# A change to a kernel

A Trainium2 kernel in Tile. Each change is traced through the code before it is run; then its result is given, and at the end why.

## The inputs

From the reference program:

~~~python
D_MODEL = 1024
BATCH = 1
SEQ = 512
DEPTH = 2
CTX_LEN = 256
GRID_W = 64
N_MOD = 6
RMS_EPS = 1e-6
NEG_INF = -1e30
D_POOL = D_MODEL // 2
POOL_WINDOWS = (2, 4, 8, 16)
D_POOL_GROUP = D_POOL // len(POOL_WINDOWS)
NA_HEAD_DIM = 64
D_NA = D_MODEL - D_POOL
NA_HEADS = D_NA // NA_HEAD_DIM
WIN_R = 8
WIN_C = 16
D_IN_EVEN = D_POOL + 3 * D_NA
RW_HEAD = 64
RW_HEADS = D_MODEL // RW_HEAD
DECAY_LORA = 64
AAA_LORA = 64
GATE_LORA = 128
GN_EPS = 64e-5
D_FF = 4 * D_MODEL
DEPTH_2 = 1
MLA_HEADS = 8
MLA_NOPE = 64
MLA_ROPE = 32
MLA_V = 64
MLA_Q_LORA = 512
MLA_KV_LORA = 256
DIL_HEADS = 8
DIL_HEAD_DIM = 64
DIL_PATTERNS = ((128, 1), (512, 4), (2048, 16))
DIL_WIDTH = DIL_HEADS * DIL_HEAD_DIM
MIX_WIDTH = MLA_HEADS * MLA_V + DIL_WIDTH
IN_COLS = MLA_Q_LORA + MLA_KV_LORA + MLA_ROPE + 3 * DIL_WIDTH
D_FF_2 = 2816
CONV_WIDTH = 3
ROPE_THETA = 10000.0
EPS = 1e-6
Q_BLOCK = 128
NEG_INF_2 = -1e30
_drawn_inputs = setup_inputs
def setup_inputs(seed=0):
    out = dict(first_inputs(seed))
    for name, value in second_inputs(seed + 1).items():
        if name != "x":
            out[name + "_2"] = value
    return out
def setup_inputs(seed=0):
    import zlib
    import numpy as np
    out = dict(_drawn_inputs(seed))
    spreads = {}
    factors = {'ev_rpb': 8.0,
     'rw_w1': 8.0,
     'rw_w2': 8.0,
     'rw_a0': 4.463,
     'rw_a1': 5.624,
     'rw_a2': 5.61,
     'rw_kk': 3.672,
     'rw_lnb': 8.0,
     'b_ada_2': 3.474,
     'g_mix_norm_2': 8.0,
     'g_q_lat_2': 8.0,
     'g_kv_lat_2': 8.0,
     'g_mla_q_nope_2': 8.0,
     'g_mla_q_pe_2': 8.0,
     'g_mla_k_nope_2': 8.0,
     'g_mla_k_pe_2': 8.0,
     'g_dil_q_2': 8.0,
     'g_dil_k_2': 8.0,
     'g_ffn_norm_2': 4.488,
     'b_conv_2': 8.0}
    for name, (base, spread) in spreads.items():
        noise = np.random.default_rng([zlib.crc32(name.encode()), seed]).standard_normal(out[name].shape)
        drawn = base * np.exp(spread * noise) if base else spread * noise
        out[name] = jnp.asarray(drawn.astype(out[name].dtype))
    for name, factor in factors.items():
        out[name] = (out[name] * factor).astype(out[name].dtype)
    return out
~~~

## The kernel

This version passes the check below. Parts that the changes do not touch are left out, as marked.

~~~python
import itertools
import math
from contextlib import ExitStack
import numpy as np
import concourse.bass as bass
import concourse.tile as tile
from concourse import mybir
F32 = mybir.dt.float32
F32R = mybir.dt.float32r
BF16 = mybir.dt.bfloat16
I32 = mybir.dt.int32
AF = mybir.ActivationFunctionType
ALU = mybir.AluOpType
AX = mybir.AxisListType
PSUM = bass.MemoryType.PSUM
DRAM = bass.MemoryType.DRAM
NX, NC_, D = 512, 256, 1024
NT = NX + NC_
NEG = -1e30
WSTART = (0, 8, 24, 32)
CH = 64
# ... lines 22 to 29 left out
def _colv(v):
    return np.ascontiguousarray(np.asarray(v, np.float32).reshape(-1, 128).T)
COLS = {}
def _cols_layout():
    names = [
# ... lines 35 to 41 stand in the diff
    o = 0
    for n, k in names:
        COLS[n] = (o, k)
        o += k
    return o
NCOLS = _cols_layout()
CST = {}
def _consts():
    parts = {}
# ... lines 51 to 69 left out
    parts["mdil"] = np.where(n > 0, np.log(np.maximum(n, 1)), NEG)
    s = np.arange(64)
    strict = (s[:, None] < s[None, :]).astype(float)
# ... lines 73 to 79 stand in the diff
    d32 = np.power(f32(10000.0), (f32(-2.0) * np.arange(16, dtype=f32) / f32(32)).astype(f32)).astype(f32)
    parts["invf"] = np.broadcast_to(np.concatenate([d64, d32]), (128, 48))
    o = 0
    cols = []
    for k, v in parts.items():
# ... lines 85 to 90 left out
def _na_index():
    idx = np.full((4, 128, 256), 15 * 31)
    for b in range(4):
        for r in range(8):
            for cl in range(16):
                c = 16 * b + cl
                cs = min(max(c - 8, 0), 48)
# ... lines 98 to 103 left out
def prep(inp):
# ... lines 105 to 108 left out
    cols = np.zeros((128, NCOLS), np.float32)
    def put(name, arr):
        o, n = COLS[name]
        assert arr.shape == (128, n), (name, arr.shape)
        cols[:, o:o + n] = arr
    put("c", _colv(g["c"]))
    put("cc", _colv(g["c_ctx"]))
    put("c2", _colv(g["c_2"]))
    put("adab0", _colv(g["ada_b"][0]))
    put("adab1", _colv(g["ada_b"][1]))
    put("adab2", _colv(g["b_ada_2"][0]))
# ... lines 120 to 132 stand in the diff
    put("gql", _colv(g["g_q_lat_2"]))
    put("gkl", _colv(g["g_kv_lat_2"]))
    one = np.ones(64, np.float32)
    put("gq", np.concatenate([g["g_mla_q_nope_2"][0], one])[:, None])
    put("gk", np.concatenate([g["g_mla_k_nope_2"][0], one])[:, None])
# ... lines 138 to 149 left out
    for i in range(2):
        a[f"w1_{i}"] = _units(g["mlp_w1"][i], 8, 256)
        w2 = g["mlp_w2"][i].reshape(8, 4, 128, 2, 512).transpose(0, 3, 2, 1, 4)
        a[f"w2_{i}"] = np.ascontiguousarray(w2).reshape(16, 128, 2048)
    rpb = g["ev_rpb"][0].reshape(8, 465)
    rpb = np.concatenate([rpb, np.full((8, 1), NEG, np.float32)], 1)
    a["nab"] = np.ascontiguousarray(rpb[:, _na_index()].transpose(1, 2, 0, 3)).reshape(4, 128, 8 * 256)
    for n in ("wr", "wk", "wv", "wo"):
# ... lines 158 to 169 stand in the diff
    a["wkpe"] = _units(win[:, 768:800], 8, 32)
    a["wqb"] = _units(g["w_q_b_2"][0], 4, 384)
    wkv = g["w_kv_b_2"][0].reshape(256, 8, 128)
    a["wkb"] = _units(np.ascontiguousarray(wkv[:, :, :64]).reshape(256, 512), 2, 512)
    a["wvb"] = _units(np.ascontiguousarray(wkv[:, :, 64:]).reshape(256, 512), 2, 512)
# ... lines 175 to 185 left out
            self.t[g] = [pool.tile([128, kb, n], F32R, name=f"{tag}_{g}{p}", tag=f"{tag}_{g}{p}") for p in ("hi", "lo")]
# ... lines 187 to 189 left out
        return [self.t[g[0]][p][:, k, g[3] % NX:g[3] % NX + g[2]] for p in (0, 1)]
class Scan:
    def __init__(self, prog):
# ... lines 193 to 219 stand in the diff
        self.side[q] = side
        return q
    def const(self, name):
        o, n = CST[name]
        t = self.cp.tile([128, n], F32, name="c_" + name)
        self.nc.sync.dma_start(t, self.p.i["cst"][:, o:o + n])
# ... lines 226 to 236 stand in the diff
    def interleave(self, work, steps, first=0):
        for k, i in enumerate(work):
            g = steps[first + k * (len(steps) - first) // len(work)]
            self.p.tc.add_manual_dep(i, g.name, mybir.DependencyInfo(mybir.DependencyClass.NoSync, mybir.DependencyReason.DATA), reason="interleave")
    def drop(self, q):
        q.release()
        self.pools.remove(q)
    def release(self, side):
        for q in [q for q in reversed(self.pools) if self.side[q] == side]:
            self.drop(q)
# ... lines 247 to 350 stand in the diff
            t = tmp[:, :(31 - s) * s].rearrange("p (a b) -> p a b", b=s)
# ... lines 352 to 358 stand in the diff
        for q in range(4):
# ... lines 360 to 448 stand in the diff
        nc.vector.tensor_scalar(v, Y[:, :8], 64e-5, None, ALU.add)
# ... lines 450 to 462 stand in the diff
        nc.vector.tensor_tensor(y, y, g, ALU.mult)
        nc.sync.dma_start(self.p.zd[rows, :], y)
class Prog:
    def __init__(self, tc, ins, out, dbg=None, stages=(0, 1, 2)):
        self.tc, self.nc, self.i, self.out, self.dbg = tc, tc.nc, ins, out, dbg
        self.stages = stages
        self.side = None
    def tap(self, name, ap):
        if self.dbg is not None and name in self.dbg:
            self.nc.sync.dma_start(self.dbg[name], ap)
    def col(self, name, j=0, n=1):
        o, k = COLS[name]
        return self.cols[:, o + j:o + j + n]
    def cst(self, name):
        o, n = CST[name]
        return self.cstt[:, o:o + n]
    def pt(self, tag, shape=(128, 512)):
        return self.psp[tag].tile(list(shape), F32, name=tag, tag=tag)
    def wload(self, src, n, queue=None):
# ... lines 482 to 484 left out
    def wsplit(self, src, n=2048, eng=None):
        nc = self.nc
        raw = self.wload(src, n)
        hi = self.wsp.tile([128, 2048], F32R, name="wh", tag="wh")
        lo = self.wsp.tile([128, 2048], F32R, name="wl", tag="wl")
        nc.scalar.copy(hi[:, :n], raw[:, :n])
        (eng or nc.vector).tensor_tensor(lo[:, :n], raw[:, :n], hi[:, :n], ALU.subtract)
        return hi, lo
    def mm3(self, out, lhs, rhs, first=True, last=True):
        mm = self.nc.tensor.matmul
        mm(out, lhs[0], rhs[0], start=first, stop=False)
        mm(out, lhs[0], rhs[1], start=False, stop=False)
        return mm(out, lhs[1], rhs[0], start=False, stop=last)
# ... lines 498 to 518 left out
        rb = rb or self.tmp.tile([128, 4, 128], F32, name="rb", tag="t")
# ... lines 520 to 523 left out
            nc.tensor.matmul(bc[:, tt * 128:(tt + 1) * 128], rb[:, tt, :], self.cst("ident"), start=True, stop=True)
# ... lines 525 to 534 left out
        ps = self.pt(f"s{g}")
# ... lines 536 to 539 left out
                nc.tensor.matmul(ps[:, :256], self.cst("one").to_broadcast([128, 128]), sq, start=i == 0, stop=i == len(blocks) - 1)
# ... lines 541 to 555 left out
            nc.tensor.transpose(ps[:, 256 + tt * 128:384 + tt * 128], acc[:, tt * 128:(tt + 1) * 128], self.cst("ident"))
# ... lines 557 to 560 left out
        return self.bcast(r, 256, ps, rb=self.gt(g).rearrange("p (t k) -> p t k", t=2))
    def modulate(self, blocks, g, bc, acol, scol, hi, lo, f32=None):
# ... lines 563 to 620 left out
        ps = self.pt(self.adatag)
        for v in range(nv):
            for m in range(2):
                nc.tensor.transpose(ps[:, (m * nv + v) * 128:(m * nv + v + 1) * 128], acc[v][:, m * 128:(m + 1) * 128], self.cst("ident"))
# ... lines 625 to 654 left out
        sums = {}
# ... lines 656 to 673 left out
    def run(self):
        tc, nc = self.tc, self.nc
        with ExitStack() as ctx:
            E = ctx.enter_context
            self.const = E(tc.tile_pool(name="const", bufs=1))
# ... lines 679 to 684 left out
            self.cols = c.tile([128, NCOLS], F32, name="cols")
            nc.sync.dma_start(self.cols, self.i["cols"])
            n = sum(CST["inve"])
            self.cstt = c.tile([128, n], F32, name="cst")
# ... lines 689 to 700 left out
        self.xp = self.tc.alloc_tile_pool(name=self.uniq("xp"), bufs=1, side="right")
# ... lines 702 to 708 left out
    def psum_swap(self, old, **bufs):
        for t in reversed(old):
            self.psp.pop(t).release()
        for t, b in bufs.items():
            self.psp[t] = self.tc.alloc_tile_pool(name="ps_" + t, bufs=b, space=PSUM)
# ... lines 714 to 787 left out
        def products():
            for u, g in [(u, g) for u in range(2) for g in groups] + self.pair_order(2, fine):
                _, v, n, o = g
                if u not in w:
                    w[u] = self.wsplit(self.i[wname][u])
                for m in range(2):
                    ps = self.pt("mm")
                    for k in range(8):
                        s = slice(k * 256 + m * 128, k * 256 + (m + 1) * 128)
                        self.mm3(ps[:, :n], (w[u][0][:, s], w[u][1][:, s]), cat(k, g), k == 0, k == 7)
                    nc.scalar.copy(y[:, u * 2 + m, o:o + n], ps[:, :n])
                if u == 3:
                    yield g
# ... lines 801 to 883 left out
    def even_mixer(self, act, ap, kv, h):
        tc, nc = self.tc, self.nc
        vd = self.dram.tile([NX, 512], F32, name="v_rows")
# ... lines 887 to 910 left out
        self.side = self.ada_vec("ada0", "adab0", self.vecs01(), range(8, 20), self.mod[0])
        with ExitStack() as ctx:
            E = ctx.enter_context
# ... lines 914 to 999 left out
        ps = self.pt("st")
        nc.tensor.matmul(ps[:, :n], poolw[:, gi * 128:(gi + 1) * 128], t[:, :n], start=True, stop=True)
        nc.scalar.activation(po[:, gi, o:o + n], ps[:, :n], AF.Copy, scale=self.col("psc", gi))
    def attend(self, p2, qt, b, qP, kT, vd, vctx, chi, clo):
        nc = self.nc
        O = self.pt("st")
# ... lines 1006 to 1049 left out
        else:
            dst = lambda t: t[:, :, :NX].rearrange("p k (r b c) -> p k r b c", r=8, b=4)[:, :, :, b, :]
            src = O.rearrange("p (k r c) -> p k r c", k=4, r=8)
        self.split_sb(dst(chi), dst(clo), src)
    def pv(self, pool, out, es, vs):
# ... lines 1055 to 1060 left out
                nc.tensor.transpose(pt[:, i * 128:(i + 1) * 128], e[:, i * 128:(i + 1) * 128], self.cst("ident"))
# ... lines 1062 to 1064 left out
        for i in range(n):
            for hh in range(2):
                bi = nc.tensor.matmul(out[hh * 64:(hh + 1) * 64], vs[hh][i], pTs[hh][:, i * 128:(i + 1) * 128], start=i == 0, stop=i == n - 1)
        return bi
# ... lines 1069 to 1079 stand in the diff
        scan.rest()
# ... lines 1081 to 1090 stand in the diff
        for u in range(4):
            nc.sync.dma_start(w[u], self.i["wo"][u])
        scan.rest(z[:, 7, :])
# ... lines 1094 to 1098 left out
        for m in range(8):
            for n in range(2):
                ps, o = self.pt("a"), slice(n * 256, n * 256 + 256)
                for k in range(early):
                    bi = nc.tensor.matmul(ps[:, :256], wcol(m, k), z[:, k, o], start=k == 0, stop=k == early - 1)
# ... lines 1104 to 1107 left out
        self.psum(mm=4, s0=1, s1=1, s2=1, b=1)
        self.adatag = "b"
        self.xp = tc.alloc_tile_pool(name="xp", bufs=1)
# ... lines 1111 to 1123 left out
        with ExitStack() as ctx:
            E = ctx.enter_context
# ... lines 1126 to 1134 left out
    def features(self, A1, bcs, xd):
# ... lines 1136 to 1138 left out
        mp, p2, hp, xxp = pool("l1m", 1), pool("l1f", 2), pool("l1h", 1), pool("l1x", 1)
# ... lines 1140 to 1150 left out
        parts = (("c", 0, NC_), ("x", 0, 255), ("x", 255, 257))
# ... lines 1152 to 1164 left out
        lp = pool("l1l", 1)
        self.tmp = pool("tmp", 3)
        self.psum(mm=4, st=3, a=1)
# ... lines 1168 to 1178 left out
        both, xo = self.groups(), (("x", 0, NX, 0),)
# ... lines 1180 to 1186 left out
        def evac_dir(dst, ps, o, n, func):
            nc.scalar.activation(dst[0:64, o:o + n], ps[0:64, :n], func)
            nc.scalar.activation(dst[64:128, o:o + n][:, ::-1], ps[64:128, :n], func)
        def split(t, n):
            hi, lo = (lp.tile([128, NT], F32R, name=k, tag=k, bufs=2) for k in ("lr_hi", "lr_lo"))
            self.split_sb(hi[:, :n], lo[:, :n], t[:, :n])
# ... lines 1193 to 1209 stand in the diff
        def gates(t):
            hi, lo = t
            w = self.wsplit(self.i["g2w"], 1024)
# ... lines 1213 to 1220 left out
        pss = [(self.pt("mm"), self.pt("mm")) for _ in both_lora]
# ... lines 1222 to 1224 left out
        ts = []
        for (_, _, func), ps in zip(both_lora, pss):
            t = p2.tile([128, NT], F32, name="lr", tag="rev")
# ... lines 1228 to 1253 stand in the diff
                if u:
                    w = self.wsplit(self.i[wname][u])
                for ms in ((0, 1),) if u == 0 else ((0,), (1,)):
                    pss = [[self.pt("mm") for g in groups] for m in ms]
# ... lines 1258 to 1264 left out
        def evac_k(b, pss):
            t = p2.tile([128, NT], F32, name="kblk", tag="kblk")
            kk = p2.tile([128, NT], F32, name="kkblk", tag="kkblk")
            kc = self.col("kk", b)
            ss = self.pt("st")
            for i, (ps, o, n) in enumerate(((pss[0], 0, NC_), (pss[1], NC_, NX))):
                nc.scalar.copy(t[:, o:o + n], ps[:, :n])
                sq = self.tmp.tile([128, 512], F32, name="sq", tag="t")
                nc.scalar.activation(sq[:, :n], ps[:, :n], AF.Square, scale=kc)
                for tt in range(n // 128):
                    c = (o // 128 + tt) * 2
                    nc.tensor.matmul(ss[:, c:c + 2], sq[:, tt * 128:(tt + 1) * 128], self.cst("sel1"), start=True, stop=True)
            v = self.small.tile([128, 12], F32, name="kkv", tag="kkv")
            nc.vector.tensor_scalar(v, ss[:, :12], 1e-24, None, ALU.max)
            r = self.rsqrt_small(v, 12)
# ... lines 1280 to 1292 stand in the diff
        nc.sync.dma_start(flip, self.i["cst"][:, o:o + n])
        def values(first):
            w, act = first
            later = lambda: None
            for u in range(4):
                if u:
                    w = self.wsplit(self.i["wv"][u])
                cs = slice(u * 256, (u + 1) * 256)
                pairs = ((NX, 0), (0, NC_), (256, NC_ + 256))
                pss = [self.pt("mm") for _ in pairs]
# ... lines 1303 to 1314 left out
                    vt = p2.tile([128, NT], F32, name="vt", tag="kblk")[:, :512]
# ... lines 1316 to 1345 left out
        scan = Scan(self)
# ... lines 1347 to 1351 left out
    def dense(self, ps, n, w, stride, off, act, o=0):
        hi, lo = act
# ... lines 1354 to 1385 left out
        for name, o, c0, half in (("qd", 0, 0, 32), ("kd", 64, 0, 32), ("q", 128, 32, 16), ("k", 160, 32, 16)):
# ... lines 1387 to 1401 left out
        sq = t2.tile([128, 512], F32, name="sq", tag="sq")[:, :h * c].rearrange("p (h c) -> p h c", h=h)
# ... lines 1403 to 1417 left out
    def stage2(self, bcs):
# ... lines 1419 to 1421 left out
        with ExitStack() as ctx:
            E = ctx.enter_context
# ... lines 1424 to 1433 left out
            t2 = ctx1.enter_context(tc.tile_pool(name="s2t", bufs=2))
            y2 = ctx1.enter_context(tc.tile_pool(name="s2y", bufs=4))
            small, self.small = self.small, ctx1.enter_context(tc.tile_pool(name="s2small", bufs=3))
            with ExitStack() as ctx2:
                E2 = ctx2.enter_context
                h1 = E2(tc.tile_pool(name="s2h", bufs=1))
# ... lines 1440 to 1473 left out
                        nc.tensor.transpose(ps[:, tt * 32:(tt + 1) * 32], kp[:, tt * 128:(tt + 1) * 128], self.cst("ident")[0:32, 0:32])
# ... lines 1475 to 1511 left out
                    def turn(u=u, ys=ys):
                        for m in range(2):
                            ps = self.pt("t")
                            for tt in range(4):
                                nc.tensor.transpose(ps[:, tt * 128:(tt + 1) * 128], ys[tt // 2][:, tt % 2 * 256 + m * 128:tt % 2 * 256 + (m + 1) * 128],
                                                    self.cst("ident"))
                            b = (u - 3) % 2 * 2 + m
                            if u < 5:
                                nc.scalar.activation(QD[:, b], ps, AF.Copy, scale=0.125)
                            else:
                                nc.scalar.copy(KD[:, b], ps)
# ... lines 1523 to 1531 left out
                        nc.tensor.transpose(ps[0:96, tt * 128:(tt + 1) * 128], ys[tt][:, h], self.cst("ident"))
# ... lines 1533 to 1620 left out
        self.psum(mm=6, s0=1, s1=1)
# ... lines 1622 to 1699 left out
    ins = {k: nc.dram_tensor(f"in_{k}_dram", v.shape, mybir.dt.from_np(v.dtype), kind="ExternalInput").ap() for k, v in arrays.items()}
# ... lines 1701 to 1706 left out
~~~

## The check

Each version is built for the chip and then run in the instruction-level simulator with its race detector on. The run must end, and the outputs must be finite and agree with the reference within bounds. A version can fail by a data race, a semaphore race, a deadlock, NaN or inf, wrong values, a read of memory that it has not written, or a refusal by the build. The simulator fills memory that was never written with NaN and refuses most reads of bytes that still belong to an earlier tile. Tile gives a tile its slot at its first write; tiles of one tag take their slots in the order in which the code first writes them, while other ready work may be reordered; a deadlock over slots is found when the kernel is built. The race detector takes semaphore waits and drains, with what follows from them, as order. Queue order serves between TensorE's matmuls and transposes, except in the row-tile case below; on another engine it does not order a compute instruction's write after an earlier compute instruction's read, whatever the distance. It also counts as data races, when nothing orders them, two engines on one PSUM bank and 32-partition quadrant, reads included; two matmuls from different row tiles of one tiling mode into one bank and quadrant; and two Pool instructions in which different Q7 cores both read or both write the same 16 partitions, the cores being counted from each operand's start partition. A wait on an engine's compute instruction covers its earlier compute instructions. Most reads of SBUF or PSUM bytes last written under another tensor's name are refused, padding included.

## Change 1, to the kernel above

~~~diff
--- before.py
+++ after.py
@@ -35,7 +35,7 @@
         ("c", 8), ("cc", 8), ("c2", 8),
         ("adab0", 48), ("adab1", 48), ("adab2", 48),
         ("ng", 64), ("psc", 4), ("mu", 48),
-        ("w0", 16), ("a0", 16), ("kk", 8), ("ka", 16), ("rk", 16), ("lng", 8), ("lnb", 8),
+        ("w0", 16), ("a0", 16), ("kk", 8), ("ka", 8), ("rk", 8), ("lng", 8), ("lnb", 8),
         ("gmix", 8), ("gql", 4), ("gkl", 2), ("gq", 1), ("gk", 1), ("gffn", 8),
         ("conv", 132), ("bconv", 44),
     ]
@@ -73,7 +73,7 @@
     incl = (s[:, None] <= s[None, :]).astype(float)
     blk = np.concatenate([strict, incl], 1)
     parts["mscan"] = np.concatenate([blk, blk], 0)
-    parts["mdiag"] = np.tile(strict[:32, :32], (4, 1))
+    parts["bdiag"] = np.kron(np.eye(2), np.ones((64, 64)))
     parts["flip"] = np.eye(128)[::-1]
     f32 = np.float32
     d64 = np.power(f32(10000.0), (f32(-2.0) * np.arange(32, dtype=f32) / f32(64)).astype(f32)).astype(f32)
@@ -120,13 +120,11 @@
     put("ng", _colv(g["norm_g"]))
     put("psc", _colv(g["ev_pool_scale"]))
     put("mu", _colv(g["rw_mu"]))
-    dj = lambda v: np.ascontiguousarray(v.reshape(2, 16, 64).transpose(0, 2, 1).reshape(128, 16))
-    dup = lambda v: np.concatenate([v.reshape(16, 64).T] * 2, 0)
-    put("w0", dj(g["rw_w0"][0]))
-    put("a0", dj(g["rw_a0"][0]))
+    put("w0", _colv(g["rw_w0"]))
+    put("a0", _colv(g["rw_a0"]))
     put("kk", _colv(g["rw_kk"]))
-    put("ka", dup(g["rw_ka"]))
-    put("rk", dup(g["rw_rk"]))
+    put("ka", _colv(g["rw_ka"]))
+    put("rk", _colv(g["rw_rk"]))
     put("lng", _colv(g["rw_lng"]))
     put("lnb", _colv(g["rw_lnb"]))
     put("gmix", _colv(g["g_mix_norm_2"]))
@@ -158,12 +156,8 @@
         a[n] = _units(g["rw_" + n][0], 8, 256)
     lora = np.concatenate([g["rw_w1"][0, 0], g["rw_w1"][0, 1], g["rw_a1"][0, 0], g["rw_a1"][0, 1], g["rw_g1"][0]], 1)
     a["lora1"] = _units(lora, 8, 128)
-    for n, key in (("w2bd", "rw_w2"), ("a2bd", "rw_a2")):
-        bd = np.zeros((128, 16, 128), np.float32)
-        w = g[key][0].reshape(2, 64, 16, 64)
-        bd[:64, :, :64] = w[0]
-        bd[64:, :, 64:] = w[1]
-        a[n] = bd.reshape(128, 2048)
+    for n in ("w2", "a2"):
+        a["rw" + n] = np.ascontiguousarray(g["rw_" + n][0]).reshape(128, 1024)
     a["g2w"] = np.ascontiguousarray(g["rw_g2"][0])
     win = g["w_in_2"][0]
     a["win2"] = _units(np.concatenate([win[:, :768], win[:, 800:]], 1), 8, 256)
@@ -193,27 +187,27 @@
         self.p, self.nc = prog, prog.nc
         nc = self.nc
         self.pools, self.side = [], {}
-        self.cp = self.cp0 = self.pool("sc_c", 1, "right")
+        self.cp = self.pool("sc_c", 1, "right")
         self.sp = self.pool("sc_s", 1, "right")
-        self.hp, self.lp = {0: self.pool("sc_h0", 1, "right")}, {True: self.pool("sc_l0", 1, "right")}
+        self.hp = {0: self.pool("sc_h0", 1, "right")}
         self.fp = self.pool("sc_f", 1, "right")
-        self.mscan, self.mdiag = self.const("mscan"), self.const("mdiag")
+        self.mscan, self.bdiag = self.const("mscan"), self.const("bdiag")
         self.mreset = self.cp.tile([128, NT], BF16, name="mreset")
         nc.vector.memset(self.mreset, 1.0)
         nc.vector.memset(self.mreset[:, ::CH], 0.0)
-        self.P = self.cp.tile([128, 2, NT // CH, 1 + CH], F32, name="P")
-        nc.gpsimd.memset(self.P, 0.0)
-        for d in range(2):
-            nc.vector.memset(self.P[d * 64:d * 64 + 64, d, :, 0:1], 1.0)
-        self.al = self.cp.tile([128, 2, 16], F32, name="al")
-        self.be = self.cp.tile([128, 2, 16], F32, name="be")
-        ka = prog.col("ka", 0, 16)
-        for slot in range(2):
-            rb, rk = (slice(0, 64), slice(64, 128)) if slot == 0 else (slice(64, 128), slice(0, 64))
-            nc.vector.memset(self.al[rb, slot, :], -0.5)
-            nc.vector.memset(self.be[rb, slot, :], -0.5)
-            nc.vector.tensor_scalar(self.al[rk, slot, :], ka[rk], 0.5, None, ALU.mult)
-            nc.vector.tensor_scalar(self.be[rk, slot, :], ka[rk], -0.5, 1.0, ALU.mult, ALU.add)
+        self.P, self.Ld = {}, {}
+        self.fixed(0)
+        self.al = self.cp.tile([128, 8], F32, name="al")
+        self.be = self.cp.tile([128, 8], F32, name="be")
+        ka = prog.col("ka", 0, 8)
+        nc.vector.tensor_scalar(self.al, ka, 0.5, None, ALU.mult)
+        nc.vector.tensor_scalar(self.be, ka, -0.5, 1.0, ALU.mult, ALU.add)
+    def fixed(self, i):
+        nc = self.nc
+        P = self.P[i] = self.cp.tile([128, 2, NT // CH, 1 + CH], F32, name=f"P{i}")
+        nc.vector.memset(P[:, :, :, 0:1], 1.0)
+        Ld = self.Ld[i] = self.cp.tile([128, 32, 32], F32, name=f"Ld{i}")
+        nc.gpsimd.memset(Ld[:, 24:, :], 0.0)
     def pool(self, name, bufs, side="left"):
         q = self.p.tc.alloc_tile_pool(name=name, bufs=bufs, side=side)
         self.pools.append(q)
@@ -226,11 +220,12 @@
         return t
     def late(self):
         nc = self.nc
-        self.p.psum_swap(("mm", "v"), b0=1, b1=1, y=2)
+        self.p.psum_swap(("mm", "v"), u=2, z=1, y=1)
         self.cp = self.pool("sc_c1", 1)
-        self.tmp, self.zp = self.pool("tmp", 3), self.pool("sc_z", 2)
-        self.lp[False] = self.pool("sc_l1", 1)
-        self.hp[1], self.hp[2] = self.pool("sc_h1", 1), self.pool("sc_h2", 1)
+        self.tmp, self.zp = self.pool("tmp", 3), self.pool("sc_z", 3)
+        self.vp, self.xp = self.pool("sc_v", 2), self.pool("sc_x", 1)
+        self.hp[1] = self.pool("sc_h1", 1)
+        self.fixed(1)
         self.T = self.cp.tile([128, 24, 64], F32, name="T")
         for q in (0, 2):
             nc.gpsimd.memset(self.T[q * 32:q * 32 + 32, :, 32:64], 0.0)
@@ -247,104 +242,94 @@
     def front(self, blk):
         nc = self.nc
         C0 = math.exp(-0.5)
-        NP = NT // CH
+        NP, NPC = NT // CH, NC_ // CH
         ident = self.p.cst("ident")
-        rows = slice(blk * 128, (blk + 1) * 128)
-        fp, P, al, be = self.fp, self.P, self.al, self.be
-        Ld = self.lp[blk % 2 == 0].tile([128, 32, 64], F32, name="Ld", tag="Ld")
-        nc.gpsimd.memset(Ld[:, 24:, :], 0.0)
-        vb = fp.tile([128, NX], F32, name="vb", tag="vb")
+        fp, hp, P, Ld = self.fp, self.hp[blk % 2], self.P[blk % 2], self.Ld[blk % 2]
         dr = (slice(0, 64), slice(64, 128))
-        PC = self.cp0.tile([128, 2, NP], F32, name="PC", tag="PC", bufs=4)
-        heads = []
-        def products(g, hd, Gs, bk):
-            p0, na, G = g * 4, 4 if g else 2, Gs[g]
-            nc_ = 8 // na
-            mask = self.mscan.rearrange("p (a t) -> p a t", a=2)
-            for c0 in range(0, 4, nc_):
-                cs = slice(c0, c0 + nc_)
-                ps = self.p.pt("a").rearrange("p (c a t) -> p c a t", c=nc_, a=na)
-                for c in range(nc_):
-                    nc.tensor.matmul(ps[:, c], bk[g][:, c0 + c].rearrange("p a t -> p (a t)"), G[:, :na, c0 + c, :], start=True, stop=True)
-                for d in range(2):
-                    o = dr[1 - d]
-                    nc.vector.tensor_tensor(G[o, d, cs], ps[o, :, d, :], mask[o, 0:1].to_broadcast([64, nc_, CH]), ALU.mult)
-                    a, us = d * 64, slice(hd * NP + p0 + c0, hd * NP + p0 + c0 + nc_)
-                    nc.scalar.copy(Ld[a:a + 32, us, :], ps[a:a + 32, :, d, :])
-                    nc.scalar.copy(Ld[a + 32:a + 64, us, 0:32], ps[a + 32:a + 64, :, d, 32:64])
-                if g:
-                    nc.vector.tensor_tensor(G[:, 6:8, cs].rearrange("p d c t -> p c d t"), ps[:, :, 2:4, :],
-                                            mask[:, 1:2].unsqueeze(1).to_broadcast([128, nc_, 2, CH]), ALU.mult)
-        def turn(g, Gs, bk):
-            pt = self.p.pt("a")
-            for c in range(4):
-                nc.tensor.transpose(pt[:, c * 128:(c + 1) * 128], bk[g][:, c].rearrange("p a t -> p (a t)"), ident)
-            b = 4 if g else 2
-            nc.scalar.copy(Gs[g][:, b:b + 2].rearrange("p d c k -> p c d k"), pt.rearrange("p (c d k) -> p c d k", c=4, d=2))
-        for hd in range(2):
-            h = blk * 2 + hd
-            def load(name, n, src):
-                t = fp.tile([128, n], F32, name=name, tag=name)
-                nc.sync.dma_start(t, src[h])
-                return t
-            base0, base1, rd = load("base0", NT, self.p.b0), load("base1", NT, self.p.b1), load("rdup", NX, self.p.rd)
-            s, ta = load("sg", NT, self.p.sd), load("ta", NT, self.p.td)
+        v3 = lambda t: t.rearrange("p (c t) -> p c t", t=CH)
+        def load(name, n, src, bufs=None):
+            t = fp.tile([128, n], F32, name=name, tag=name, bufs=bufs)
+            nc.sync.dma_start(t, src)
+            return t
+        k, kk, r = load("kin", NT, self.p.kd[blk]), load("kkin", NT, self.p.kkd[blk]), load("rin", NX, self.p.rd[blk])
+        order = (lambda t: ((slice(0, NT), t),),
+                 lambda t: ((slice(0, NC_), t[:, NC_ - 1::-1]), (slice(NC_, NT), t[:, :NC_ - 1:-1])))
+        brk = hp.tile([128, 128], F32, name="brk")
+        nc.gpsimd.tensor_scalar(brk, self.bdiag, self.p.col("rk", blk), None, ALU.mult)
+        bon = self.p.pt("a")
+        TW, A = [], []
+        for d in range(2):
+            s, ta = load("sg", NT, self.p.sd[blk, d]), load("ta", NT, self.p.td[blk, d])
             cs = fp.tile([128, NT], F32, name="cs", tag="cs")
-            v3 = lambda t: t.rearrange("p (c t) -> p c t", t=CH)
             nc.vector.tensor_tensor_scan(cs, self.mreset, s, 0.0, ALU.mult, ALU.add)
-            for d in range(2):
-                nc.scalar.activation(P[dr[d], d, :, 1:], v3(cs)[dr[d]], AF.Exp, scale=-C0)
-                nc.vector.tensor_copy(PC[dr[d], hd, :], P[dr[d], d, :, CH])
+            nc.scalar.activation(P[:, d, :, 1:], v3(cs), AF.Exp, scale=-C0)
             nc.scalar.activation(cs, cs, AF.Exp, scale=C0)
-            f0 = fp.tile([128, NT], F32, name="f0", tag="sg")
-            nc.scalar.activation(f0, ta, AF.Identity, scale=al[:, 0, h:h + 1], bias=be[:, 0, h:h + 1])
-            nc.scalar.activation(ta, ta, AF.Identity, scale=al[:, 1, h:h + 1], bias=be[:, 1, h:h + 1])
-            nc.vector.tensor_tensor(f0, f0, base0, ALU.mult)
-            nc.vector.tensor_tensor(ta, ta, base1, ALU.mult)
-            bk = []
+            bk = fp.tile([128, NP, 3, CH], F32, name="bk", tag="bk", bufs=2)
+            f = bk[:, :, 1, :]
+            nc.scalar.activation(f, v3(ta), AF.Identity, scale=self.al[:, blk:blk + 1], bias=self.be[:, blk:blk + 1])
+            for o, t in order[d](kk):
+                nc.vector.scalar_tensor_tensor(ta[:, o], ta[:, o], 1.0, t, ALU.add, ALU.mult)
+            for o, t in order[d](k):
+                c = slice(o.start // CH, o.stop // CH)
+                nc.vector.tensor_tensor(f[:, c], f[:, c], v3(t), ALU.mult)
+            pr = fp.tile([128, NX], F32, name="prod", tag="sg")
+            nc.vector.tensor_tensor(v3(pr), v3(r if d == 0 else r[:, ::-1]), f[:, NPC:], ALU.mult)
+            nc.tensor.matmul(bon, brk, pr if d == 0 else pr[:, ::-1], start=d == 0, stop=d == 1)
+            nc.vector.tensor_tensor(bk[:, :, 0, :], v3(ta), v3(cs), ALU.mult)
+            nc.vector.tensor_tensor(f, f, v3(cs), ALU.mult)
+            nc.scalar.copy(bk[dr[1], :, 2, :], bk[dr[1], :, 0, :])
+            ac, al = hp.tile([128, NPC, 1, CH], F32, name=f"ac{d}"), hp.tile([128, NP - NPC, 2, CH], F32, name=f"al{d}")
+            ks = (kk[:, :NC_], kk[:, NC_:]) if d == 0 else (kk[:, NC_ - 1::-1], kk[:, :NC_ - 1:-1])
+            for t, x, ps in ((ac, ks[0], slice(0, NPC)), (al, ks[1], slice(NPC, NP))):
+                nc.vector.scalar_tensor_tensor(t[:, :, 0, :], v3(x), -0.5, P[:, d, ps, :CH], ALU.mult, ALU.mult)
+            nc.vector.tensor_tensor(al[:, :, 1, :], v3(r if d == 0 else r[:, ::-1]), P[:, d, NPC:, 1:], ALU.mult)
+            tw = [hp.tile([128, 8 if i else 4, 2, 3 if i else 2, CH], F32, name=f"tw{d}{i}") for i in range(2)]
+            side = lambda h, c: bk[dr[h], c, h:h + 2, :].rearrange("p a t -> p (a t)")
             for g in range(3):
-                t = fp.tile([128, 4, 2, CH], F32, name="bk", tag="bk", bufs=4)
-                gs = slice(g * 4, g * 4 + 4)
-                nc.vector.tensor_tensor(t[:, :, 0, :], v3(f0)[:, gs], v3(cs)[:, gs], ALU.mult)
-                nc.vector.tensor_tensor(t[:, :, 1, :], v3(ta)[:, gs], v3(cs)[:, gs], ALU.mult)
-                bk.append(t)
-            Gs = []
-            for g in range(3):
-                G = self.hp[blk % 3].tile([128, 8 if g else 4, 4, CH], F32, name="G", tag=f"G{g > 0}", bufs=4 if g else 2)
-                gs = slice(g * 256, (g + 1) * 256)
-                for d, kk in enumerate((base0, base1)):
-                    nc.vector.tensor_tensor(G[:, d], v3(kk[:, gs]), P[:, d, g * 4:(g + 1) * 4, :CH], ALU.mult)
-                if g:
-                    r = v3(rd[:, (g - 1) * 256:g * 256]).unsqueeze(1).to_broadcast([128, 2, 4, CH])
-                    nc.vector.tensor_tensor(G[:, 2:4], r, P[:, :, g * 4:(g + 1) * 4, 1:], ALU.mult)
-                Gs.append(G)
-            pr = fp.tile([128, NX], F32, name="prod", tag="cs")
-            nc.vector.tensor_tensor(pr[0:64, :], rd[0:64, :], ta[0:64, NC_:], ALU.mult)
-            nc.vector.tensor_tensor(pr[64:128, :][:, ::-1], rd[64:128, :], f0[64:128, NC_:], ALU.mult)
-            bon = self.p.pt("a")
-            vr = slice(hd * 64, hd * 64 + 64)
-            nc.tensor.matmul(bon[vr, :], self.p.col("rk", h).to_broadcast([128, 64]), pr, start=True, stop=True)
-            nc.scalar.copy(vb[vr, :], bon[vr, :])
-            heads.append(Gs)
-            for g in range(4):
-                if g < 3:
-                    products(g, hd, Gs, bk)
-                if g:
-                    turn(g - 1, Gs, bk)
-        nc.sync.dma_start(self.p.bd[rows, :], vb)
-        self.now = blk, heads, Ld, PC
+                na, t = (2, tw[1][:, g * 4 - 4:g * 4]) if g else (1, tw[0])
+                pss = [self.p.pt("a")[:, :4 * na * CH].rearrange("p (c a t) -> p c a t", c=4, a=na) for h in range(2)]
+                for c in range(4):
+                    for h in range(2):
+                        rhs = al[dr[h], (g - 1) * 4 + c] if g else ac[dr[h], c]
+                        nc.tensor.matmul(pss[h][:, c], side(h, g * 4 + c), rhs.rearrange("p a t -> p (a t)"), start=True, stop=True)
+                for h in range(2):
+                    mask = self.mscan.rearrange("p (a t) -> p a t", a=2)[:, :na].unsqueeze(1).to_broadcast([128, 4, na, CH])
+                    nc.vector.tensor_tensor(t[:, :, h, :na, :], pss[h], mask, ALU.mult)
+                if g == 1:
+                    continue
+                n, c0 = (8, 4) if g else (4, 0)
+                pts = [self.p.pt("a") for h in range(2)]
+                for c in range(n):
+                    for h in range(2):
+                        nc.tensor.transpose(pts[h][:, c * 64:(c + 1) * 64], side(h, c0 + c), ident[dr[h], dr[h]])
+                for h in range(2):
+                    nc.scalar.copy(tw[g > 0][:, :, h, na, :], pts[h][:, :n * 64].rearrange("p (c k) -> p c k", k=64))
+                for q in range(4):
+                    rows = slice(q * 32, q * 32 + 32)
+                    nc.scalar.copy(Ld[rows, d * NP + c0:d * NP + c0 + n], tw[g > 0][rows, :, q // 2, 0, q % 2 * 32:q % 2 * 32 + 32])
+            TW.append(tw)
+            A.append((ac, al))
+        vb = hp.tile([128, NX], F32, name="vb")
+        nc.scalar.copy(vb, bon)
+        self.now = blk, TW, A, vb
     def rest(self, z=None):
         nc = self.nc
-        NP = NT // CH
-        blk, heads, Ld, PC = self.now
+        NP, NPC = NT // CH, NC_ // CH
+        blk, TW, A, vb = self.now
+        P, Ld = self.P[blk % 2], self.Ld[blk % 2]
         rows = slice(blk * 128, (blk + 1) * 128)
         dr = (slice(0, 64), slice(64, 128))
         T = self.T
+        tw = lambda d, p: TW[d][1][:, p - NPC] if p >= NPC else TW[d][0][:, p]
+        V = self.vp.tile([128, 2, NP, 64], F32, name="V")
+        for d in range(2):
+            for h in range(2):
+                cols = slice(blk * 128 + h * 64, blk * 128 + h * 64 + 64)
+                nc.sync.dma_start(V[dr[1 - h], d], self.p.vt[d, :, cols].rearrange("(c t) k -> t c k", t=CH))
         sp = self.sp
         M = sp.tile([128, 32, 32], F32, name="M")
         tmp = sp.tile([128, 32 * 32], F32, name="Mt", tag="Mt")
-        nc.gpsimd.tensor_tensor(Ld[:, :24, :32], Ld[:, :24, :32], self.mdiag.unsqueeze(1).to_broadcast([128, 24, 32]), ALU.mult)
-        nc.vector.transpose(M, Ld[:, :, :32].rearrange("p u t -> p t u"))
+        nc.vector.transpose(M, Ld.rearrange("p u t -> p t u"))
         for s in range(1, 31):
             a = M[:, s + 1:, s:s + 1].to_broadcast([128, 31 - s, s])
             b = M[:, s:s + 1, :s].to_broadcast([128, 31 - s, s])
@@ -352,7 +337,7 @@
             nc.gpsimd.tensor_tensor(t, a, b, ALU.mult)
             nc.gpsimd.tensor_tensor(M[:, s + 1:, :s], M[:, s + 1:, :s], t, ALU.add)
         nc.gpsimd.memset(M.rearrange("p a b -> p (a b)")[:, 0:1024:33], 1.0)
-        Tt = Ld[:, :, :32]
+        Tt = Ld
         Dd = sp.tile([128, 32, 32], F32, name="Dd", tag="Mt")
         nc.vector.transpose(Tt.rearrange("p u t -> p t u"), M)
         nc.vector.transpose(Dd.rearrange("p u s -> p s u"), M.rearrange("p t s -> p s t"))
@@ -360,89 +345,90 @@
             r = slice(q * 32, q * 32 + 32)
             c0 = (q % 2) * 32
             nc.scalar.copy(T[r, :, c0:c0 + 32], Dd[r, :24, :])
-        for hd in range(2):
+        F = sp.tile([128, 24, 32], F32, name="F")
+        for d in range(2):
+            us = slice(d * NP, (d + 1) * NP)
             fps = self.p.pt("f")
             for p in range(NP):
-                for d in range(2):
-                    a, b = d * 64, d * 64 + 32
-                    nc.tensor.matmul(fps[b:b + 32, p * 32:(p + 1) * 32], Ld[a:a + 32, hd * NP + p, 32:64], Dd[a:a + 32, hd * NP + p, :],
+                for h in range(2):
+                    a, b = h * 64, h * 64 + 32
+                    nc.tensor.matmul(fps[b:b + 32, p * 32:(p + 1) * 32], tw(d, p)[a:a + 32, h, 0, 32:64], Dd[a:a + 32, d * NP + p, :],
                                      start=True, stop=True)
-            Fs = Ld[:, hd * NP:(hd + 1) * NP, 32:64]
-            for d in range(2):
-                b = d * 64 + 32
-                nc.scalar.copy(Fs[b:b + 32], fps[b:b + 32, :NP * 32].rearrange("p (c k) -> p c k", k=32))
+            for h in range(2):
+                b = h * 64 + 32
+                nc.scalar.copy(F[b:b + 32, us], fps[b:b + 32, :NP * 32].rearrange("p (c k) -> p c k", k=32))
             tps = self.p.pt("f")
             for p in range(NP):
-                for d in range(2):
-                    a, b = d * 64, d * 64 + 32
-                    nc.tensor.matmul(tps[b:b + 32, p * 32:(p + 1) * 32], Tt[b:b + 32, hd * NP + p, :], Fs[b:b + 32, p, :],
-                                     start=True, stop=True)
-            for d in range(2):
-                b = d * 64 + 32
-                nc.scalar.copy(T[b:b + 32, hd * NP:(hd + 1) * NP, 0:32], tps[b:b + 32, :NP * 32].rearrange("p (c k) -> p c k", k=32))
-        def fold(g):
+                for h in range(2):
+                    b = h * 64 + 32
+                    nc.tensor.matmul(tps[b:b + 32, p * 32:(p + 1) * 32], Tt[b:b + 32, d * NP + p, :], F[b:b + 32, d * NP + p, :], start=True, stop=True)
+            for h in range(2):
+                b = h * 64 + 32
+                nc.scalar.copy(T[b:b + 32, us, 0:32], tps[b:b + 32, :NP * 32].rearrange("p (c k) -> p c k", k=32))
+        FX = [self.xp.tile([128, 4, 2, 2 if g else 1, CH], F32, name=f"FX{g}") for g in range(3)]
+        for g in range(3):
             n = 2 if g else 1
-            for hd in range(2):
-                G = heads[hd][g]
-                pp = self.p.pt("f").rearrange("p (c a k) -> p c a k", c=4, a=2)
-                for c in range(4):
+            for c0 in range(0, 4, 4 // n):
+                pp = self.p.pt("f").rearrange("p (c d k) -> p c d k", c=4 // n, d=2)
+                for c in range(4 // n):
                     for d in range(2):
-                        nc.tensor.matmul(pp[dr[d], c, :n, :], T[dr[d], hd * NP + g * 4 + c, :],
-                                         G[dr[d], 4 + d:8:2, c, :] if g else G[dr[d], 2 + d, c, :].unsqueeze(1), start=True, stop=True)
-                for d in range(2):
-                    o = G[dr[d], 4 + d:8:2] if g else G[dr[d], 2 + d].unsqueeze(1)
-                    nc.scalar.copy(o.rearrange("p a c k -> p c a k"), pp[dr[d], :, :n, :])
+                        for h in range(2):
+                            nc.tensor.matmul(pp[dr[h], c, d], T[dr[h], d * NP + g * 4 + c0 + c, :],
+                                             tw(d, g * 4 + c0 + c)[dr[h], h, 1:].rearrange("p a k -> p (a k)"), start=True, stop=True)
+                nc.scalar.copy(FX[g][:, c0:c0 + 4 // n].rearrange("p c d a k -> p c d (a k)"), pp)
         Y = self.p.pt("y")
-        ZU = [None] * (NP + 1)
-        def new_zu(p):
-            t = self.zp.tile([128, 2, 2, 2, 64], F32, name="ZU", tag=f"ZU{blk % 2}")
-            if p < NP:
-                for d in range(2):
-                    r = slice(64, 128) if d == 0 else slice(0, 64)
-                    src = self.p.vt[d, p * CH:(p + 1) * CH, rows]
-                    nc.sync.dma_start(t[r, d].rearrange("p z h k -> p z (h k)"), src.unsqueeze(1).to_broadcast([64, 2, 128]))
-            return t
-        ZU[0] = new_zu(0)
-        for d in range(2):
-            nc.gpsimd.memset(ZU[0][d * 64:d * 64 + 64, d, 0], 0.0)
-        for g in range(3):
-            fold(g)
+        each = [(h, d) for h in range(2) for d in range(2)]
+        yc = lambda p, d: slice((p - 4) * 64, (p - 3) * 64) if d == 0 else slice((NP - 1 - p) * 64, (NP - p) * 64)
+        val = lambda h, d, p: V[dr[1 - h], d, p]
+        for p in range(NPC, NP):
+            for h, d in each:
+                nc.tensor.matmul(Y[dr[h], yc(p, d)], val(h, d, p), tw(d, p)[dr[1 - h], h, 1, ::1 - 2 * d], start=p == NPC and d == 0, stop=False)
+        def begin(p):
+            U = self.p.pt("u")
+            for h, d in each:
+                bi = nc.tensor.matmul(U[dr[h], d * 64:d * 64 + 64], tw(d, p)[dr[1 - h], h, 0], val(h, d, p), start=d == 0, stop=p == 0 and d == 1)
+            return U, bi
+        def zbegin(p):
+            zq = self.p.pt("z")[:, :128].rearrange("p (d k) -> p d k", d=2)
+            for h, d in each:
+                nc.tensor.matmul(zq[dr[h], d], tw(d, p)[dr[1 - h], h, 2 if p >= NPC else 1], val(h, d, p), start=d == 0, stop=False)
+            return zq
         steps = self.steps = []
+        Z, zq, (U, bi) = None, zbegin(0), begin(0)
         for p in range(NP):
+            g, c = p // 4, p % 4
+            at = [A[d][1][:, p - NPC] if g else A[d][0][:, p] for d in range(2)]
+            if 0 < p < NP - 1:
+                zq = zbegin(p)
+            if Z is not None:
+                for h, d in each:
+                    bi = nc.tensor.matmul(U[dr[h], d * 64:d * 64 + 64], at[d][dr[h], 0], Z[dr[h], d], start=False, stop=d == 1)
+            steps.append(bi.ins)
+            X = self.zp.tile([128, 2, 64], F32, name="X")
+            nc.scalar.copy(X, U[:, :128].rearrange("p (d k) -> p d k", d=2))
+            Zn = None
             if p + 1 < NP:
-                ZU[p + 1] = new_zu(p + 1)
-            zu, g, c = ZU[p], p // 4, p % 4
-            ps = self.p.pt(f"b{blk % 2}")
-            h3 = lambda o: ps[:, o:o + 128].rearrange("p (h k) -> p h k", h=2)
-            x3, z3 = h3(0), h3(128)
-            for hd in range(2):
-                for d in range(2):
-                    bi = nc.tensor.matmul(x3[dr[d], hd, :], heads[hd][g][:, d, c, :], zu[:, d, 0, hd, :], start=True, stop=True)
-            steps.append(bi.ins)
-            nc.scalar.copy(zu[dr[0], 0, 1], x3[dr[0]])
-            nc.vector.tensor_copy(zu[dr[1], 1, 1], x3[dr[1]])
-            if p + 1 < NP:
-                for hd in range(2):
-                    for d in range(2):
-                        nc.tensor.matmul(z3[dr[d], hd, :], self.p.cst("ident")[:, dr[d]], zu[:, d, 0, hd, :], start=True, stop=False)
-                        bi = nc.tensor.matmul(z3[dr[d], hd, :], heads[hd][g][:, (4 if g else 2) + d, c, :], zu[:, d, 1, hd, :], start=False, stop=True)
+                if Z is not None:
+                    nc.tensor.matmul(zq, self.p.cst("ident"), Z, start=False, stop=False)
+                U, bn = begin(p + 1)
+                for h, d in each:
+                    bi = nc.tensor.matmul(zq[dr[h], d], FX[g][dr[h], c, d, 1 if g else 0], X[dr[h], d], start=False, stop=d == 1)
                 steps.append(bi.ins)
-                for d in range(2):
-                    nc.vector.tensor_tensor(ZU[p + 1][dr[d], d, 0], z3[dr[d]], PC[dr[d], :, p].unsqueeze(2).to_broadcast([64, 2, 64]), ALU.mult)
-            if p >= 4:
-                yc = slice((p - 4) * 64, (p - 3) * 64), slice((NP - 1 - p) * 64, (NP - p) * 64)
-                for d in range(2):
-                    for hd in range(2):
-                        tk = slice(None, None, 1 - 2 * d)
-                        for i in range(2):
-                            nc.tensor.matmul(Y[dr[hd], yc[d]], zu[:, d, i, hd, :], heads[hd][g][:, 2 + 4 * i + d, c, tk],
-                                             start=p == 4 and d + i == 0, stop=p == NP - 1 and d + i == 2)
+                Zn = self.zp.tile([128, 2, 64], F32, name="Z")
+                nc.vector.tensor_tensor(Zn, zq, P[:, :, p, CH:].to_broadcast([128, 2, 64]), ALU.mult)
+            if g:
+                for h, d in each:
+                    tk = slice(None, None, 1 - 2 * d)
+                    nc.tensor.matmul(Y[dr[h], yc(p, d)], Z[dr[h], d], at[d][dr[h], 1, tk], start=False, stop=False)
+                    nc.tensor.matmul(Y[dr[h], yc(p, d)], X[dr[h], d], FX[g][dr[h], c, d, 0, tk], start=False, stop=p == NP - 1 and d == 1)
+            Z = Zn
         y = self.tmp.tile([128, NX], F32, name="ysb", tag="t")
         nc.scalar.copy(y, Y)
         if blk == 0:
             self.p.tap("ysum0", y)
         sq = self.tmp.tile([128, 512], F32, name="sq", tag="t")
         nc.scalar.activation(sq, y, AF.Square)
+        Y = self.p.pt("f")
         for tt in range(4):
             nc.tensor.matmul(Y[:, tt * 2:tt * 2 + 2], sq[:, tt * 128:(tt + 1) * 128], self.p.cst("sel64"), start=True, stop=True)
         v = self.p.small.tile([128, 8], F32, name="gnv", tag="gnv")
@@ -450,13 +436,12 @@
         r = self.p.rsqrt_small(v, 8, sqrt=False)
         g = self.tmp.tile([128, NX], F32, name="rb", tag="t")
         bc = self.p.bcast(r, NX, Y, ng=2, rb=g.rearrange("p (t k) -> p t k", k=128))
-        vb = sq
-        nc.sync.dma_start(vb, self.p.vd[rows, :])
-        nc.sync.dma_start(g, self.p.bd[rows, :])
-        nc.gpsimd.tensor_tensor(vb, vb, g, ALU.mult)
+        vd = sq
+        nc.sync.dma_start(vd, self.p.vd[rows, :])
+        nc.gpsimd.tensor_tensor(vd, vd, vb, ALU.mult)
         nc.sync.dma_start(g, self.p.gd[rows, :])
         nc.vector.scalar_tensor_tensor(y, y, self.p.col("lng", blk), bc, ALU.mult, ALU.mult)
-        nc.vector.scalar_tensor_tensor(y, y, self.p.col("lnb", blk), vb, ALU.add, ALU.add)
+        nc.vector.scalar_tensor_tensor(y, y, self.p.col("lnb", blk), vd, ALU.add, ALU.add)
         if z is not None:
             nc.vector.tensor_tensor(z, y, g, ALU.mult)
             return
@@ -1069,11 +1054,11 @@
     def layer1(self, bcs):
         tc, nc = self.tc, self.nc
         dt = lambda n, shape: self.dram.tile(shape, F32, name=n)
-        self.b0, self.b1 = dt("b0", [16, 128, NT]), dt("b1", [16, 128, NT])
-        self.rd, self.vd = dt("rd", [16, 128, NX]), dt("vd", [D, NX])
+        self.kd, self.kkd = dt("kd", [8, 128, NT]), dt("kkd", [8, 128, NT])
+        self.rd, self.vd = dt("rd", [8, 128, NX]), dt("vd", [D, NX])
         self.vt = dt("vt", [2, NT, D])
-        self.zd, self.gd, self.bd = dt("zd", [D, NX]), dt("gd", [D, NX]), dt("bd", [D, NX])
-        self.sd, self.td = dt("sd", [16, 128, NT]), dt("td", [16, 128, NT])
+        self.zd, self.gd = dt("zd", [D, NX]), dt("gd", [D, NX])
+        self.sd, self.td = dt("sd", [8, 2, 128, NT]), dt("td", [8, 2, 128, NT])
         xd = dt("xd", [128, 8, NX])
         scan = self.features(self.make_cols(1, self.col("ng", 32, 8), 1, 0, True), bcs, xd)
         scan.late()
@@ -1081,10 +1066,9 @@
         for blk in range(1, 7):
             scan.front(blk)
             scan.rest()
-            if blk == 5:
-                scan.drop(scan.hp[2])
         scan.front(7)
         scan.drop(scan.fp)
+        scan.drop(scan.hp[0])
         wop = tc.alloc_tile_pool(name="l1w", bufs=1, side="right")
         z, yp = wop.tile([128, 8, NX], F32, name="z"), wop.tile([128, 8, NX], F32, name="yp")
         w = [wop.tile([128, 2048], F32, name=f"wo{u}") for u in range(4)]
@@ -1193,17 +1177,18 @@
             return hi, lo
         def lora2(wname, t, bias, dst, sigmoid):
             hi, lo = t
-            w = self.wsplit(self.i[wname])
-            for h in range(16):
-                s = slice(h * 128, (h + 1) * 128)
-                u = p2.tile([128, NT], F32, name="lr_out", tag=("kblk", "kkblk", "rev")[h % 3])
+            w = self.wsplit(self.i[wname], 1024)
+            for i in range(16):
+                b, d = i // 2, i % 2
+                s, rows = slice(b * 128, (b + 1) * 128), slice(d * 64, d * 64 + 64)
+                u = p2.tile([128, NT], F32, name="lr_out", tag=("kblk", "kkblk", "rev")[i % 3])
                 for o, n in ((0, 512), (512, 256)):
                     ps = self.pt("mm")
-                    self.mm3(ps[:, :n], (w[0][:, s], w[1][:, s]), (hi[:, o:o + n], lo[:, o:o + n]))
-                    nc.scalar.activation(u[:, o:o + n], ps[:, :n], AF.Tanh, scale=0.5, bias=bias[:, h:h + 1])
+                    self.mm3(ps[:, :n], (w[0][rows, s], w[1][rows, s]), (hi[rows, o:o + n], lo[rows, o:o + n]))
+                    nc.scalar.activation(u[:, o:o + n], ps[:, :n], AF.Tanh, scale=0.5, bias=bias[:, d * 8 + b:d * 8 + b + 1])
                 if sigmoid:
                     nc.gpsimd.tensor_scalar(u, u, 0.5, 0.5, ALU.mult, ALU.add)
-                nc.sync.dma_start(dst[h], u)
+                nc.sync.dma_start(dst[b, d], u)
         hw = lp.tile([128, 2, 16], F32, name="hw")
         nc.vector.tensor_scalar(hw[:, 0, :], self.col("w0", 0, 16), 0.5, None, ALU.mult)
         nc.vector.tensor_scalar(hw[:, 1, :], self.col("a0", 0, 16), 0.5, None, ALU.mult)
@@ -1228,26 +1213,17 @@
             evac_dir(t, ps[0], 0, NC_, func)
             evac_dir(t, ps[1], NC_, NX, func)
             ts.append(split(t, NT))
-        lora2("w2bd", ts[0], hw[:, 0], self.sd, True)
+        lora2("rww2", ts[0], hw[:, 0], self.sd, True)
         ps = self.pt("mm")
         lora(5, 2, ("x", 0, NX), ps)
         t = p2.tile([128, NT], F32, name="lr", tag="rev")
         nc.scalar.activation(t[:, :NX], ps, AF.Tanh, scale=0.5)
         nc.vector.tensor_scalar(t[:, :NX], t[:, :NX], 0.5, 0.5, ALU.mult, ALU.add)
         tg = split(t, NX)
-        lora2("a2bd", ts[1], hw[:, 1], self.td, False)
+        lora2("rwa2", ts[1], hw[:, 1], self.td, False)
         first = lambda j, wname, groups: (self.wsplit(self.i[wname][0]), mix(j, groups))
         wk = first(2, "wk", both)
         gates(tg)
-        def rev(src, n, b, fwd, bwd):
-            r = p2.tile([128, NT], F32, name="rev", tag="rev")
-            if n == NT:
-                nc.gpsimd.tensor_copy(r[:, 0:NC_][:, ::-1], src[:, 0:NC_])
-                nc.gpsimd.tensor_copy(r[:, NC_:NT][:, ::-1], src[:, NC_:NT])
-            else:
-                nc.gpsimd.tensor_copy(r[:, 0:n][:, ::-1], src)
-            nc.sync.dma_start(fwd[2 * b:2 * b + 2, 0:64, :], src)
-            nc.sync.dma_start(bwd[2 * b:2 * b + 2, 64:128, :], r[:, :n])
         def proj(first, wname, groups, evac):
             w, act = first
             for u in range(4):
@@ -1280,13 +1256,13 @@
             for o, n in ((0, NC_), (NC_, NX)):
                 bc = self.bcast(r[:, o // 64:(o + n) // 64], n, ng=2)
                 nc.vector.scalar_tensor_tensor(kk[:, o:o + n], t[:, o:o + n], kc, bc[:, :n], ALU.mult, ALU.mult)
-            rev(t, NT, b, self.b1, self.b0)
-            rev(kk, NT, b, self.b0, self.b1)
+            nc.sync.dma_start(self.kd[b], t)
+            nc.sync.dma_start(self.kkd[b], kk)
         proj(wk, "wk", both, evac_k)
         def evac_r(b, pss):
             t = p2.tile([128, NT], F32, name="rblk", tag="kblk")
             nc.scalar.copy(t[:, :NX], pss[0])
-            rev(t[:, :NX], NX, b, self.rd, self.rd)
+            nc.sync.dma_start(self.rd[b], t[:, :NX])
         proj(first(0, "wr", xo), "wr", xo, evac_r)
         flip = mp.tile([128, 128], F32, name="flip")
         o, n = CST["flip"]
~~~

### Trace

1. Hunks in order.
- Layout: `ka`, `rk` shrink to 8 columns; `w0`, `a0` become `_colv`; `mdiag` becomes `bdiag` [128,128]; `rww2`, `rwa2` are [128,1024].
- `__init__`/`fixed`: `P0`, `P1` [128,2,12,65], `Ld0`, `Ld1` [128,32,32], `al`, `be` [128,8].
- `late`: PSUM `u=2, z=1, y=1`; new pools `sc_v` (2), `sc_x` (1); `sc_z` has 3 slots.
- `front`: partitions now hold the two heads; new `bk`, `ac`, `al`, `tw`, `brk`, `bon`, `pss`, `pts` (tag "a"), `vb`.
- `rest`: `V`, `F`, `FX`, `X`, `Z`; PSUM tags f, u, z, y; `Y` reassigned to "f".
- `layer1`, `lora2`, `evac_k`, `evac_r`: DRAM `kd`, `kkd`, `rd`, `sd`, `td`; `rev` removed; `hp[0]` dropped.

2. PSUM count. The old swap added 1+1+2 = 4 banks; the new one adds 2+1+1 = 4. The pools of "a" and "f" are made in lines left out. `bon` is live from d=0 to `nc.scalar.copy(vb, bon)` beside the pairs `pss` and `pts`. With three slots the pairs rotate freely; with two, `pss[0]` is released only after its mask multiply, and `pss[1]` takes its slot after that. The slot count of "a" after the swaps is not printed, so this stays open.

3. Host data and `lora2`. `_colv(rw_w0)` of [1,2,1024] gives column d*8+b, matching `bias[:, d * 8 + b]`. `rww2` has rows d*64+r, columns 1024; `w[0][rows, s]` and `hi[rows, ...]` start on the same partition. i=0 uses rows 0:64, i=1 rows 64:128, each `ps` its own tile, so no tile takes both row tiles. `hi[64:128]` was written reversed by `evac_dir`, so `sd[b,1]` is in reversed time, as `order[1]` expects.

4. Reversal indices. `t[:, NC_ - 1::-1]` runs 255..0; `t[:, :NC_ - 1:-1]` runs 767..256, 512 columns, matching `slice(NC_, NT)`. Chunk slices are 0:4 and 4:12.

5. `side`. h=0 reads `bk[0:64, c, 0:2]`: b then k. h=1 reads `bk[64:128, c, 1:3]`: k then b. Slot 2 is written on partitions 64:128 by `nc.scalar.copy(bk[dr[1], :, 2, :], ...)` and read only there. So in `pss[h]` the b rows lie at `dr[h]` and the k rows at `dr[1-h]`. b = (ta+1)·kk·cs = 2a·kk·cs against −0.5·kk·P, so the factors cancel. `pss[0]` and `pss[1]` are separate tiles, one per row tile; the same holds for `pts`.

6. Writes of `tw`. tw[0] [128,4,2,2,64]: slot 0 by the g=0 multiply, slot 1 by the g=0 transpose copy. tw[1] [128,8,2,3,64]: slots 0,1 by g=1 (chunks 0:4) and g=2 (4:8), slot 2 at g=2 for 8 chunks, 512 columns. `Ld` rows: q=0 takes h=0 columns 0:32; q=3 takes h=1 columns 32:64; units d*12+0..3 and d*12+4..11 cover 0..23, and 24: is memset in `fixed`. `M` row 31, column 31 makes `Tt` overwrite `Ld[:, 24:]` with finite values on later blocks; every read has a writer.

7. `pr` tag "sg", one slot. `s` is read only by the scan, so it is released before `pr` is written; the next `s` load waits on the `bon` matmul, which waits on `pr`, `brk` and, at d=0, a slot of "a". No cycle arises here.

8. `V`. `V[dr[1 - h], d]` for both h and d covers all 128 partitions; `val(h, d, p)` starts on `dr[1-h]`, matching the k rows of `tw`.

9. Row tiles in `Y`. One tile, one bank. The opening loop has operands on `dr[1-h]` and output `Y[dr[h], yc]`: for h=0, K=64 on partitions 64:128, output quadrants 0–1. The `if g:` block has `Z[dr[h], d]` and `X[dr[h], d]`: for h=0, rows 0:64, output quadrants 0–1 again. Same 64×64 mode, different row tile, same bank and quadrants. The check counts this as a race unless a wait or drain orders them. The first such write at p=4 comes after waits on `X` copies and `Z` multiplies of this block, and these waited on `U`/`zq` matmuls written after the opening loop. That order holds only if Tile keeps the opening loop ahead in the queue; it needs all of `V`, `tw`, and the `y` slot, and may be placed later.

10. Row tiles in `U`. `begin(p)` writes `U[dr[h], d*64..]` with `tw(d, p)[dr[1 - h], h, 0]` and `val`, rows `dr[1-h]`. The later `nc.tensor.matmul(U[dr[h], ...], at[d][dr[h], 0], Z[dr[h], d], start=False)` uses rows `dr[h]`. Trip p=0: `begin(1)` is written before the `FX` matmuls into `zq`; `Zn` waits on those; trip p=1 waits on `Zn`. If `begin(1)` stays ahead of the `FX` matmuls in the queue, the wait by VectorE on them covers it. `begin(1)` has early inputs and a free second slot, so this order is likely but rests on scheduling.

11. Row tiles in `zq`, p=0. `zbegin(0)` uses rows `dr[1-h]` into `zq[dr[h], d]`; then `begin(0)`; the `X` copy waits on `begin(0)`; the `FX`·`X` matmuls on rows `dr[h]` wait on `X`. Covered if `zbegin(0)` precedes `begin(0)`.

12. Row tiles in `zq`, p=1. `zbegin(1)` needs the single z slot, freed by the `Zn` multiply of p=0; the `U` matmuls need that same `Zn`. Both become ready together, and `zbegin(1)` is written first, so it goes ahead by priority. `X` waits on the `U` matmuls, `FX`·`X` waits on `X`: the chain orders them. The identity matmul has K=128, another mode. At p=5 the pattern repeats. At p=10 likewise; at p=11 `zq` is not written. The placement of `zbegin` before the `U` matmuls suggests this chain is intended, yet no manual dependency pins it.

13. Remaining matmuls. `fps`: rows a, output a+32, one row tile per quadrant. `tps`, `pp`: rows and output coincide. `pp` is 4//n·2·(64n) = 512 columns for n=1 and n=2.

14. Written-bits. `U`: start at d=0 clears the bank on the two quadrants of h, d=1 overwrites, the `Z` matmuls add. At p=0 there is no `Z` term, as the zero state requires. `zq` and `Y` follow the same rule, the idiom that the Trainium skill, PSUM — Partial Sum Buffer, gives for disjoint columns. `Y` columns: d=0 p=4 gives 0:64, d=1 p=11 gives 0:64, which adds the two directions. `bon` accumulates d=0 and the re-reversed d=1.

15. Engines. `X` is one ScalarE read of `U`; `Zn` has one PSUM input. GpSimd `brk` and `vd*vb` use all 128 partitions from 0. The Pool masking of `Ld` is gone, replaced by the strict `mscan` mask. `hp[0]` is dropped after `rest` of block 6, its last reader; block 7 uses `hp[1]`. The SBUF total cannot be formed from the printed lines.

16. Weighing. No fault certain on every schedule was found. The possible ones are a row-tile race in `Y`, `U` or `zq` if Tile reorders the queue, then a slot deadlock on "a", then space. The riskiest access is the `FX`·`X` write into `zq[dr[h], d]`, closed by `nc.scalar.copy(X, U...)` waiting on matmuls queued after `zbegin`. The forecast is a pass, with the race as the main alternative.

Verdict before the run: it passes the check (chance of passing: 57 in 100).

### Result

The version passed the check. It also gave the right result on a Trainium2 chip.

## Why change 1 passed

A near version failed with a data race:

~~~text
PsumBankConflict: PSUM bank conflict (core 0): PE WRITE(z_14132) and the earlier PE WRITE(z_14132) both use PSUM bank 6, partitions 64-95, and nothing orders them: the earlier instruction is PE instruction #7277 and engine PE is only synchronized with PE instructions through #7276. PSUM collision: two Tensor Engine matmuls from different row tiles (stationary operands at SBUF partitions 0 and 64, tiling mode 64x64) write the same PSUM bank quadrant (partitions 64-127 and 64-127) without ordering. The PE array runs different row tiles of one tiling mode concurrently; on trn2 this is NRT error 1004 (PSUM_COLLISION) at 4 or more fp32 columns per matmul and silently wrong sums at 1-2 columns.
[cut]
~~~

From that version to this one:

~~~diff
--- before.py
+++ after.py
@@ -389,13 +389,16 @@
                 bi = nc.tensor.matmul(U[dr[h], d * 64:d * 64 + 64], tw(d, p)[dr[1 - h], h, 0], val(h, d, p), start=d == 0, stop=p == 0 and d == 1)
             return U, bi
+        def zbegin(p):
+            zq = self.p.pt("z")[:, :128].rearrange("p (d k) -> p d k", d=2)
+            for h, d in each:
+                nc.tensor.matmul(zq[dr[h], d], tw(d, p)[dr[1 - h], h, 2 if p >= NPC else 1], val(h, d, p), start=d == 0, stop=False)
+            return zq
         steps = self.steps = []
-        Z, (U, bi) = None, begin(0)
+        Z, zq, (U, bi) = None, zbegin(0), begin(0)
         for p in range(NP):
             g, c = p // 4, p % 4
             at = [A[d][1][:, p - NPC] if g else A[d][0][:, p] for d in range(2)]
-            if p + 1 < NP:
-                zq = self.p.pt("z")[:, :128].rearrange("p (d k) -> p d k", d=2)
-                for h, d in each:
-                    nc.tensor.matmul(zq[dr[h], d], tw(d, p)[dr[1 - h], h, 2 if g else 1], val(h, d, p), start=d == 0, stop=False)
+            if 0 < p < NP - 1:
+                zq = zbegin(p)
             if Z is not None:
                 for h, d in each:
~~~

The easiest place to break is the one-slot `z` bank. `zbegin` writes `zq[dr[h], d]` from operands on `dr[1 - h]`; the `FX`·`X` matmuls write the same quadrants from `dr[h]`. The Trainium skill, PSUM — Partial Sum Buffer, states that two row tiles of one tiling mode may not write one bank and quadrant unsynchronised; the check does not accept queue order between them.

Only a wait orders them: `FX`·`X` waits on `nc.scalar.copy(X, U...)`, which waits on the last `U` matmul and so covers every earlier TensorE instruction. `zbegin` must therefore precede that matmul. For p=1 to 10 the `Z` matmuls into `U` follow `zbegin(p)`. At p=0 `Z` is `None`, so the last `U` writer is `begin(0)`, and `Z, zq, (U, bi) = None, zbegin(0), begin(0)` puts `zbegin(0)` first.

The near version ran `begin(0)` before the loop and wrote `zq` afterwards. Its message names tile `z`, bank 6, row tiles 0 and 64 in 64x64 mode, output partitions 64-127 (h=1), with PE synchronized through #7276 and the earlier write at #7277. The two versions differ only in where the p=0 opening matmuls into `zq` stand, so the pair is one of those, of h=1, against `FX`·`X`. In written order the h=0 matmuls would follow `begin(0)` first, and the queue is not printed, so which matmul is #7276 cannot be read off; the last `begin(0)` matmul, on which the `X` copy waits, fits. The message gives error 1004 on trn2 at such widths (64 columns; no chip run of the near version is shown).

The trace in hindsight. Step 11 decided it: "Covered if `zbegin(0)` precedes `begin(0)`" is exactly the line the near version lacked, and step 12 closed p=1 to 10 by the same chain. One reason in step 6 is false: after the 32×32 transpose the units of `Ld` lie on the partitions of `M`, so `Ld[:, 24:]` is rewritten from partitions 24 to 31 of each quadrant of `M` (zeros with the memset diagonal of ones), not from row 31, column 31; the values are finite as it concluded. Step 16 named the right access and wait, without singling out p=0 as the exposed trip.

Step 2 rested on left-out lines (slots of "a" and "f"), step 15 on a space total that could not be formed; the build's success settles both. Steps 9, 10 and 12 leaned on Tile keeping the written order of the matmuls; the clean race check settles that for this build.

To carry over. Where one PSUM bank and quadrant takes matmuls from two row tiles of one tiling mode with no drain between them, find the wait that the later matmul inherits and check that the earlier one is queued before the TensorE instruction waited on. Check the first trip apart, where a prologue or a skipped `if Z is not None` branch changes which instruction that is.
